# A change to a kernel

A Trainium2 kernel in raw Bass. Each change is traced through the code before it is run; then its result is given, and at the end why.

## The inputs

From the reference program:

~~~python
D_MODEL = 1024
BATCH = 1
SEQ = 512
DEPTH = 2
D_MIX = D_MODEL
D_CONV = D_MIX // 2
CONV_WIDTH = 31
CONV_PAD = CONV_WIDTH // 2
HEAD_DIM = 64
N_Q_HEADS = (D_MIX - D_CONV) // HEAD_DIM
N_KV_HEADS = 2
GQA_GROUP = N_Q_HEADS // N_KV_HEADS
D_ATTN = N_Q_HEADS * HEAD_DIM
D_KV = N_KV_HEADS * HEAD_DIM
D_IN = 2 * D_CONV + D_ATTN + 2 * D_KV
WINDOW = 128
BLOCK = 128
D_FF = 2816
EPS = 1e-6
kernel_name = "hybrid_conformer_conv_swa_alibi_macaron"
_drawn_inputs = setup_inputs
def setup_inputs(seed: int = 0) -> dict:
    key = jax.random.key(seed)
    ks = jax.random.split(key, 24)
    f32 = jnp.float32
    def nrm(k, shape, scale):
        return jax.random.normal(k, shape, f32) * scale
    def gain(k, shape):
        return 1.0 + 0.02 * jax.random.normal(k, shape, f32)
    return {
        "x": jax.random.normal(ks[0], (BATCH, SEQ, D_MODEL), f32),
        "ffn1_norm": gain(ks[1], (DEPTH, D_MODEL)),
        "ffn1_w_gate": nrm(ks[2], (DEPTH, D_MODEL, D_FF), D_MODEL ** -0.5),
        "ffn1_w_up": nrm(ks[3], (DEPTH, D_MODEL, D_FF), D_MODEL ** -0.5),
        "ffn1_w_down": nrm(ks[4], (DEPTH, D_FF, D_MODEL), D_FF ** -0.5),
        "mix_norm": gain(ks[5], (DEPTH, D_MODEL)),
        "w_in": nrm(ks[6], (DEPTH, D_MODEL, D_IN), D_MODEL ** -0.5),
        "conv_w": nrm(ks[7], (DEPTH, CONV_WIDTH, D_CONV), CONV_WIDTH ** -0.5),
        "conv_b": nrm(ks[8], (DEPTH, D_CONV), 0.01),
        "conv_ln_g": gain(ks[9], (DEPTH, D_CONV)),
        "conv_ln_b": nrm(ks[10], (DEPTH, D_CONV), 0.01),
        "attn_sink": nrm(ks[11], (DEPTH, N_Q_HEADS), 0.5),
        "out_norm_conv": gain(ks[12], (DEPTH, D_CONV)),
        "out_norm_attn": gain(ks[13], (DEPTH, D_ATTN)),
        "w_out": nrm(ks[14], (DEPTH, D_MIX, D_MODEL), D_MIX ** -0.5),
        "ffn2_norm": gain(ks[15], (DEPTH, D_MODEL)),
        "ffn2_w_gate": nrm(ks[16], (DEPTH, D_MODEL, D_FF), D_MODEL ** -0.5),
        "ffn2_w_up": nrm(ks[17], (DEPTH, D_MODEL, D_FF), D_MODEL ** -0.5),
        "ffn2_w_down": nrm(ks[18], (DEPTH, D_FF, D_MODEL), D_FF ** -0.5),
        "final_norm": gain(ks[19], (D_MODEL,)),
    }
def setup_inputs(seed=0):
    import zlib
    import numpy as np
    out = dict(_drawn_inputs(seed))
    spreads = {}
    factors = {'ffn1_norm': 4.496,
     'conv_b': 3.895,
     'conv_ln_g': 12.707,
     'conv_ln_b': 27.69,
     'out_norm_conv': 18.704,
     'out_norm_attn': 16.702,
     'ffn2_norm': 7.03,
     'final_norm': 8.002}
    for name, (base, spread) in spreads.items():
        noise = np.random.default_rng([zlib.crc32(name.encode()), seed]).standard_normal(out[name].shape)
        drawn = base * np.exp(spread * noise) if base else spread * noise
        out[name] = __import__('jax').numpy.asarray(drawn.astype(out[name].dtype))
    for name, factor in factors.items():
        out[name] = (out[name] * factor).astype(out[name].dtype)
    return out
~~~

## The kernel

This version passes the check below. Parts that the changes do not touch are left out, as marked.

~~~python
import math
from contextlib import ExitStack
import numpy as np
import concourse.bass as bass
from concourse import mybir
P = 128
D_MODEL, SEQ, DEPTH, D_FF = 1024, 512, 2, 2816
D_CONV, CONV_WIDTH, HEAD_DIM = 512, 31, 64
N_Q_HEADS, N_KV_HEADS = 8, 2
GROUP = N_Q_HEADS // N_KV_HEADS
CONV_PAD = CONV_WIDTH // 2
EPS = 1e-6
MASKED = 1e30
ND = D_MODEL // P
NF = D_FF // P
NC = D_CONV // P
NB = SEQ // P
RING = 4
BANKS = 4
# ... lines 20 to 29 left out
STATS = ["ffn1", "mix", "mean", "var", "attn", "conv", "ffn2"]
ROOTS = [s for s in STATS if s != "mean"]
G_MIX, G_FFN2, G_NEXT = 0, 8, 16
CONV_W = 24
CONV_B = CONV_W + NC * CONV_WIDTH
LN_G, LN_B, G_CONV, G_ATTN = CONV_B + 4, CONV_B + 8, CONV_B + 12, CONV_B + 16
SINK = CONV_B + 20
N_PAR = SINK + N_Q_HEADS
# ... lines 38 to 41 left out
I32 = mybir.dt.int32
def keys_of(b):
    first = max(0, b - 1)
# ... lines 45 to 50 stand in the diff
    turns = [("scores", g, c) for g in range(AHEAD) for c in range(GROUP)]
    for g in range(2 * NB):
        for c in range(GROUP):
            turns.append(("turned", g, c))
            if g + AHEAD < 2 * NB:
# ... lines 56 to 58 left out
ATT_BANKS = 6
N_GROUPS = 2 * NB
N_UNITS = N_GROUPS * GROUP
# ... lines 62 to 68 left out
def encoder(nc, xT, first_gain, params, w_gu, w_down, w_in, w_out, out):
    with ExitStack() as ctx:
        def sb(name, shape, dt=F32, stack=ctx):
            return stack.enter_context(nc.sbuf_tensor(name, shape, dt))
        def sem(name):
            return ctx.enter_context(nc.semaphore(name))
        x = sb("x", [P, ND, SEQ])
        xs_hi = sb("xs_hi", [P, ND, SEQ], F32R)
# ... lines 77 to 81 left out
        sq = sb("sq", [P, SEQ])
        sq_sum = sb("sq_sum", [P, SEQ])
        zero = sb("zero", [P, 1])
        pool_taps = sb("pool_taps", [P, SEQ])
        std = sb("std", [P, SEQ])
        rstd = sb("rstd", [P, SEQ])
        std_token = sb("std_token", [P, NB])
        rstd_token = sb("rstd_token", [P, NB])
        dist = sb("dist", [P, 3 * P])
        ident = sb("ident", [P, P])
        ones = sb("ones", [P, P])
        q_scale = sb("q_scale", [P, NC])
        eps = sb("eps", [P, 1])
        gain0 = sb("gain0", [P, ND])
        par = sb("par", [P, N_PAR])
# ... lines 97 to 106 left out
        with ExitStack() as region:
# ... lines 108 to 117 left out
            v_hi = sb("v_hi", [P, NB, P], F32R, region)
            v_lo = sb("v_lo", [P, NB, P], F32R, region)
            y_attn = sb("y_attn", [P, NC, SEQ], F32, region)
        probs = [prob[:, i] for i in range(2)]
        probs.append(work[:].rearrange("p m n -> p (m n)")[:, 0:GROUP * 3 * P]
                     .rearrange("p (c n) -> p c n", c=GROUP))
# ... lines 124 to 129 stand in the diff
            result = sb("result", [P, ND, SEQ], F32, region)
            dist_int = sb("dist_int", [P, 3 * P], I32, region)
            dist_neg = sb("dist_neg", [P, 3 * P], F32, region)
        x_squares = result
        bank = [ctx.enter_context(nc.psum_tensor(f"bank{i}", [P, SEQ], F32)) for i in range(8)]
        att_bank, side_bank = bank[4:7] + [bank[0], bank[2], bank[3]], bank[7]
        landed = [sem(f"landed{i}") for i in range(RING)]
        gain_landed = sem("gain_landed")
        x_landed = [sem(f"x_landed{i}") for i in range(4)]
        par_landed = sem("par_landed")
        hi_made = sem("hi_made")
        split = sem("split")
# ... lines 142 to 148 left out
        x_made = sem("x_made")
        x_half = sem("x_half")
        x_hi_made = sem("x_hi_made")
# ... lines 152 to 154 left out
        spread = sem("spread")
        rstd_copied = sem("rstd_copied")
        squared = sem("squared")
        sq_added = sem("sq_added")
        stat_made = sem("stat_made")
        std_made = sem("std_made")
        rstd_made = sem("rstd_made")
# ... lines 162 to 190 left out
        y_split = sem("y_split")
        y_squared = sem("y_squared")
        centred = sem("centred")
# ... lines 194 to 200 stand in the diff
        def turn_no(l, n):
            return l * LAYER_TURNS + n
        def stat_no(l, name):
            return l * len(STATS) + STATS.index(name)
        def root_no(l, name):
            return l * len(ROOTS) + ROOTS.index(name)
        def prep_no(l, which):
            return l * 3 + which
# ... lines 209 to 212 left out
        FFNS = [(0, 0, 0, 0, "ffn1"), (FFN_SLOTS + MIX_SLOTS, FFN_TURNS + MIX_TURNS, NF, 2, "ffn2")]
        MIX_S, MIX_T = FFN_SLOTS, FFN_TURNS
        stat_bank = {"attn": side_bank, "mean": att_bank[0], "var": att_bank[1], "conv": att_bank[2]}
        block = ctx.enter_context(nc.Block())
        @block.sync
        def _(sp):
            def load(l, n, r, src, width):
                sp.wait_ge(split, slot_no(l, n) + 1)
                sp.dma_start(stage[:, r, 0:width], src).then_inc(landed[r], 16)
            def ffn_loads(l, which, base):
# ... lines 223 to 226 left out
                if which == 0:
                    sp.wait_ge(x_split, prep_no(l, 0) * ND + ND)
                    sp.dma_start(par[:], params[bass.ds(l, 1)].rearrange("o p n -> p (o n)")).then_inc(par_landed, 16)
                with sp.Fori(0, ND) as m:
# ... lines 231 to 235 left out
            with sp.Fori(0, DEPTH) as l:
                ffn_loads(l, 0, 0)
                for s, (t, *half) in enumerate(IN_SLOTS):
# ... lines 239 to 241 left out
                    load(l, MIX_S + s, s % RING, src, width)
                for s in range(8):
                    src = w_out[bass.ds(l, 1), s].rearrange("o p n -> p (o n)")
# ... lines 245 to 257 stand in the diff
            nc.gpsimd.affine_select(out=ident[:], in_=ident[:], compare_op=ALU.not_equal, fill=1.0, base=0,
                                    pattern=[[-1, P]], channel_multiplier=1).then_inc(consts_p, 1)
            pool.wait_ge(consts_v, 3)
# ... lines 261 to 263 left out
            nc.gpsimd.affine_select(out=dist[:], in_=dist[:], compare_op=ALU.is_ge, fill=MASKED, base=2 * P,
                                    pattern=[[-1, 3 * P]], channel_multiplier=1).then_inc(consts_p, 1)
            def low(l, n, r):
# ... lines 267 to 278 stand in the diff
                    for j in range(4):
                        low(l, base + i * 4 + j + RING, j)
                at = base + 2 * NF
                for j in range(4):
                    low(l, at + RING + j, j)
                add_square(next_prep, 0, first=True)
                with pool.Fori(1, ND - 1) as m:
                    for j in range(4):
                        low(l, at + m * 4 + RING + j, j)
                    add_square(next_prep, m)
                if not last:
                    for j in range(4):
# ... lines 291 to 296 stand in the diff
                add_square(prep_no(l, 0), ND - 1)
                ffn_steps(l, 0, prep_no(l, 1), last=False)
                def mix_low(s):
                    low(l, MIX_S + s + RING, s % RING)
                def add_products(first, count):
                    for n in range(first, first + count):
# ... lines 303 to 308 left out
                        start = zero[:, 0:1].to_broadcast([P, SEQ])
                        nc.gpsimd.tensor_tensor(pool_taps[:], start if t == 0 else pool_taps[:], product[n % 2][:],
                                                ALU.add).then_inc(tap_added, 1)
                def normalise(g):
                    n = keys_of(g // 2)[1] * P
                    for c in range(GROUP // 2, GROUP):
                        unit = probs[g % PROBS][:, c, 0:n]
                        pool.wait_ge(exped, l * N_UNITS + g * GROUP + c + 1)
                        pool.wait_ge(r_den_made, l * N_GROUPS + g + 1)
                        nc.gpsimd.tensor_tensor(unit, unit, r_den[:, g % PROBS, c:c + 1].to_broadcast([P, n]),
                                                ALU.mult).then_inc(normed_p, 1)
# ... lines 320 to 333 left out
                for t in range(12):
                    mix_low(t)
# ... lines 336 to 338 left out
                mix_low(12)
                mix_low(13)
# ... lines 341 to 343 left out
                for g in range(N_GROUPS - 1):
                    normalise(g + 1)
                    add_products(done, P_SPREAD[11 + g])
                    done += P_SPREAD[11 + g]
                    if g == 1:
# ... lines 349 to 359 stand in the diff
                        pool.wait_ge(evicted, turn_no(l, MIX_T + OUT_A_TURN + m) + 1 + BANKS)
                        nc.gpsimd.tensor_tensor(x[:, m, :], x[:, m, :], work[:, m % BANKS, :],
                                                ALU.add).then_inc(x_half, 1)
# ... lines 363 to 373 stand in the diff
                act.wait_ge(landed[r], uses * 16 + 16)
                act.wait_ge(used, slot_no(l, n) + 1)
# ... lines 376 to 386 stand in the diff
                nc.scalar.activation(std[:], source[:], ACT.Sqrt, bias=eps[:], scale=1.0 / count).then_inc(std_made, 1)
            def ffn_steps(l, base, turns, name, last):
                root(l, name, side_bank, D_MODEL)
                with act.Fori(0, NF // 2) as i:
                    for j in range(2):
                        f = i * 2 + j
                        high(l, base + f * 2 + RING, 2 * j, uses_of(l, base // RING + 1 + i, 0))
                        act.wait_ge(evicted, turn_no(l, turns + f * 2) + 1 + BANKS)
                        nc.scalar.activation(work[:, 2 * j, :], work[:, 2 * j, :], ACT.Silu).then_inc(silu_made, 1)
                        high(l, base + f * 2 + 1 + RING, 2 * j + 1, uses_of(l, base // RING + 1 + i, 0))
                at = base + 2 * NF
                def down(m):
                    for j in range(4):
                        high(l, at + m * 4 + RING + j, j, uses_of(l, at // RING + 1 + m, 0))
                with act.Fori(0, ND - 1) as m:
                    down(m)
                if not last:
                    down(ND - 1)
            act.dma_start(gain0[:], first_gain).then_inc(gain_landed, 16)
            for i in range(4):
# ... lines 407 to 417 stand in the diff
                ffn_steps(l, 0, 0, "ffn1", last=False)
                def mix_high(s):
                    high(l, MIX_S + s + RING, s % RING, uses_of(l, (MIX_S + s) // RING + 1, 0))
                def tile_ready(t):
                    act.wait_ge(evicted, turn_no(l, MIX_T + t) + 1 + BANKS)
                def gate_tanh(t):
                    tile_ready(t)
                    nc.scalar.activation(work[:, t % BANKS, :], work[:, t % BANKS, :], ACT.Tanh,
                                         scale=0.5).then_inc(tanh_made, 1)
                def exp_scores(g, c):
# ... lines 428 to 431 left out
                    nc.scalar.activation(unit, unit, ACT.Exp, bias=neg_max[:, g % PROBS, c:c + 1], scale=-1.0,
                                         accum_out=p_sum[:, g % PROBS, c:c + 1]).then_inc(exped, 1)
                def exp_sink(g):
                    act.wait_ge(sink_ready, l * N_GROUPS + g + 1)
                    nc.scalar.activation(sink_exp[:, g % PROBS, :], sink_arg[:, g % PROBS, :], ACT.Exp).then_inc(sink_exped, 1)
                def normalise(g):
                    act.wait_ge(r_den_made, l * N_GROUPS + g + 1)
                    act.wait_ge(exped, l * N_UNITS + g * GROUP + GROUP)
                    for c in range(GROUP // 2):
                        unit = probs[g % PROBS][:, c, 0:keys_of(g // 2)[1] * P]
                        nc.scalar.activation(unit, unit, ACT.Copy, scale=r_den[:, g % PROBS, c:c + 1]).then_inc(normed_a, 1)
                def products(first, count):
                    for n in range(first, first + count):
# ... lines 445 to 449 left out
                        nc.scalar.activation(product[n % 2][:], glu[:, c, t:t + SEQ], ACT.Copy,
                                             scale=par[:, at:at + 1]).then_inc(tap_product, 1)
                def turned_high(g, c):
                    n = keys_of(g // 2)[1]
                    act.wait_ge(turned, l * N_UNITS + g * GROUP + c + 1)
                    if g >= 2 and c == 0:
                        act.wait_ge(o_made, l * N_GROUPS + g - 1)
                    src = att_bank[ATT["turned", g, c] % ATT_BANKS][:, 0:n * P].rearrange("p (k q) -> p k q", q=P)
                    nc.scalar.activation(pt_hi[:, g % 2, 0:n, c, :], src, ACT.Copy).then_inc(pt_hi_made, 1)
                root(l, "mix", side_bank, D_MODEL)
                done = 0
                for t in range(12):
# ... lines 462 to 465 left out
                    elif name == "k":
                        tile_ready(t)
                        nc.scalar.activation(k_hi[:], work[:, t % BANKS, :], ACT.Copy).then_inc(qk_hi, 1)
                    elif name[0] == "q":
                        c = int(name[1])
                        tile_ready(t)
                        nc.scalar.activation(q_hi[:, c, :], work[:, t % BANKS, :], ACT.Copy).then_inc(qk_hi, 1)
                        if c == 0:
                            act.wait_ge(v_turned, l + 1)
                            nc.scalar.activation(v_hi[:].rearrange("p b d -> p (b d)"), side_bank[:],
                                                 ACT.Copy).then_inc(v_hi_made, 1)
# ... lines 477 to 495 left out
                for g in range(N_GROUPS):
                    p = P_SPREAD[11 + g] if g + 1 < N_GROUPS else 0
                    for c in range(GROUP):
                        turned_high(g, c)
                        if c and g + AHEAD < N_GROUPS:
                            exp_scores(g + AHEAD, c - 1)
                        elif c == 0 and g and g + 1 < N_GROUPS:
                            exp_scores(g + 1, GROUP - 1)
                            exp_sink(g + 1)
                        if c == 2 and g + 1 < N_GROUPS:
                            normalise(g + 1)
# ... lines 507 to 516 stand in the diff
                    nc.scalar.activation(std_token[:], source[:, 0:NB], ACT.Sqrt, bias=eps[:],
                                         scale=1.0 / D_CONV).then_inc(std_made, 1)
                def square_channels(c):
                    act.wait_ge(centred, l * NC + c + 1)
                    nc.scalar.activation(channel_squares[:, c, :], y_conv[:, c, :], ACT.Square).then_inc(y_squared, 1)
                def high_attention(c):
                    nc.scalar.activation(xs_hi[:, c, :], y_attn[:, c, :], ACT.Copy,
                                         scale=par[:, G_ATTN + c:G_ATTN + c + 1]).then_inc(y_hi_made, 1)
                square_channels(0)
                square_channels(1)
                act.wait_ge(o_evicted, l * N_GROUPS + N_GROUPS)
                high_attention(0)
                high_attention(1)
                square_channels(2)
                high_attention(2)
                high_attention(3)
# ... lines 533 to 539 stand in the diff
                    act.wait_ge(ln_scaled, l * NC + c + 1)
                    nc.scalar.activation(y_conv[:, c, :], y_conv[:, c, :], ACT.Silu,
                                         bias=par[:, LN_B + c:LN_B + c + 1],
                                         scale=par[:, LN_G + c:LN_G + c + 1]).then_inc(ln_silu, 1)
                    act.wait_ge(ln_silu, l * NC + c + 1)
                    nc.scalar.activation(y_hi[:, c, :], y_conv[:, c, :], ACT.Copy,
                                         scale=par[:, G_CONV + c:G_CONV + c + 1]).then_inc(y_hi_made, 1)
                mix_high(17)
                for c in range(NC):
                    nc.scalar.activation(squares[:, c, :], y_conv[:, c, :], ACT.Square).then_inc(y_squared, 1)
# ... lines 550 to 562 stand in the diff
            dve.sem_inc(rstd_made, 1)
            nc.vector.memset(ones[:], 1.0).then_inc(consts_v, 1)
            dve.wait_ge(consts_p, 1)
            nc.vector.tensor_copy(dist[:], dist_int[:]).then_inc(consts_v, 1)
            dve.wait_ge(consts_v, 2)
            nc.vector.tensor_scalar(dist_neg[:], dist[:], -1.0, None, ALU.mult)
            nc.vector.memset(eps[:], EPS)
# ... lines 570 to 577 left out
            def split_x(prep, m, gain, gain_at):
                dve.wait_ge(x_hi_made, prep * ND + m + 1)
# ... lines 580 to 582 left out
            def recip(l, name, to=rstd):
                dve.wait_ge(std_made, root_no(l, name) + 1)
                nc.vector.reciprocal(to[:], std[:]).then_inc(rstd_made, 1)
            def rstd_ready(l, name):
                dve.wait_ge(rstd_made, root_no(l, name) + 2)
            def tile_summed(l, slot):
                dve.wait_ge(used, slot_no(l, slot) + 1 + RING)
            def scale_tile(b, w, inc=1):
                nc.vector.tensor_tensor(work[:, w, :], bank[b][:], rstd[:], ALU.mult).then_inc(evicted, inc)
            def own(l, turn):
                dve.wait_ge(evicted, turn_no(l, turn) + 1 + BANKS)
            def ffn_steps(l, base, turns, h_base, prep, name, gain_at):
                recip(l, name)
                with dve.Fori(0, NF // 2) as i:
                    rstd_ready(l, name)
                    for j in range(2):
# ... lines 599 to 605 left out
                        nc.vector.tensor_tensor(work[:, 2 * j + 1, :], work[:, 2 * j, :], work[:, 2 * j + 1, :],
                                                ALU.mult).then_inc(h_made, 1)
                        dve.wait_ge(h_made, h_no + 1)
                        nc.vector.tensor_scalar(chunk(h_hi, f), work[:, 2 * j + 1, :], 1.0, None,
                                                ALU.mult).then_inc(h_hi_made, 1)
# ... lines 611 to 613 left out
                with dve.Fori(0, ND // 4) as i:
                    dve.wait_ge(par_landed, l * 16 + 16)
                    for j in range(4):
                        m = i * 4 + j
                        tile_summed(l, base + 2 * NF + m * 4 + 3)
                        nc.vector.scalar_tensor_tensor(chunk(x, m), bank[j][:], 0.5, chunk(x, m), ALU.mult,
                                                       ALU.add).then_inc(evicted, 1)
                        own(l, turns + 2 * NF + m)
                        high_x(m, par, gain_at)
                        split_x(prep, m, par, gain_at)
                        dve.wait_ge(sq_added, prep * ND + m)
                        nc.vector.tensor_tensor(sq[:], chunk(x, m), chunk(x, m), ALU.mult).then_inc(squared, 1)
            def high_x(m, gain, gain_at):
                nc.vector.tensor_scalar(chunk(xs_hi, m), chunk(x, m), column(gain, gain_at + m), None,
                                        ALU.mult).then_inc(x_hi_made, 1)
            dve.wait_ge(gain_landed, 16)
            for m in range(ND):
                if m % 2 == 0:
# ... lines 632 to 637 stand in the diff
                    dve.wait_ge(sq_added, m)
                nc.vector.tensor_tensor(sq_sum[:], x_squares[:, 0, :] if m == 1 else sq_sum[:], x_squares[:, m, :],
                                        ALU.add).then_inc(sq_added, 2 if m == 1 else 1)
            with dve.Fori(0, DEPTH) as l:
                ffn_steps(l, 0, 0, 0, prep_no(l, 1), "ffn1", G_MIX)
# ... lines 643 to 646 left out
                def tile(t, inc=1):
                    in_summed(t)
                    if IN_TILES[t][0] == "a":
                        nc.vector.scalar_tensor_tensor(work[:, t % BANKS, :], bank[t % BANKS][:], 0.5, rstd[:],
                                                       ALU.mult, ALU.mult).then_inc(evicted, inc)
# ... lines 652 to 658 left out
                def gate(c):
# ... lines 660 to 662 left out
                    nc.vector.scalar_tensor_tensor(glu[:, c, CONV_PAD:CONV_PAD + SEQ], work[:, tg % BANKS, :], 1.0,
                                                   work[:, ta % BANKS, :], ALU.add, ALU.mult).then_inc(glu_made, 1)
                def taps(first, count):
                    for n in range(first, first + count):
# ... lines 667 to 681 left out
                        elif t == 1:
                            nc.vector.tensor_scalar(into, h, w, None, ALU.mult).then_inc(tapped, 1)
                        else:
                            nc.vector.scalar_tensor_tensor(into, h, w, into, ALU.mult, ALU.add).then_inc(tapped, 1)
# ... lines 686 to 695 left out
                def bias_scores(g, c, first_tap, n_taps):
                    b, kv = divmod(g, 2)
                    first, n = keys_of(b)
# ... lines 699 to 719 left out
                def denominators(g):
                    dve.wait_ge(sink_exped, l * N_GROUPS + g + 1)
# ... lines 722 to 724 left out
                    dve.wait_ge(den_made, l * N_GROUPS + g + 1)
                    nc.vector.reciprocal(r_den[:, g % PROBS, :], den[:, g % PROBS, :]).then_inc(r_den_made, 1)
# ... lines 727 to 732 left out
                def evict_o(g):
                    b, kv = divmod(g, 2)
                    rows = slice(HEAD_DIM * kv, HEAD_DIM * (kv + 1))
                    dve.wait_ge(o_made, l * N_GROUPS + g + 1)
                    nc.vector.tensor_copy(y_attn[rows, :, b * P:(b + 1) * P],
                                          side_bank[rows, :].rearrange("p (c q) -> p c q", q=P)).then_inc(o_evicted, 1)
                nc.vector.memset(glu[:, :, 0:CONV_PAD], 0.0).then_inc(padded, 1)
                nc.vector.memset(glu[:, :, CONV_PAD + SEQ:], 0.0).then_inc(padded, 1)
                nc.vector.tensor_scalar(neg_sink[:], par[:, SINK:SINK + N_Q_HEADS], -1.0, None,
                                        ALU.mult).then_inc(neg_sink_made, 1)
# ... lines 743 to 750 left out
                for t in range(2, 12):
                    name = IN_TILES[t]
                    if name[0] == "q":
                        c = int(name[1])
                        in_summed(t)
                        nc.vector.scalar_tensor_tensor(work[:, t % BANKS, :], bank[t % BANKS][:], q_scale[:, c:c + 1],
                                                       rstd[:], ALU.mult, ALU.mult).then_inc(evicted, 1)
# ... lines 758 to 804 left out
                def token_recip(name):
                    dve.wait_ge(std_made, root_no(l, name) + 1)
                    nc.vector.reciprocal(rstd_token[:], std_token[:]).then_inc(rstd_made, 1)
                def take_rstd(n, name):
                    dve.wait_ge(spread, l * 3 + 2 + n)
                    nc.vector.tensor_copy(rstd[:], stat_bank[name][:]).then_inc(rstd_copied, 1)
                    dve.wait_ge(rstd_copied, l * 2 + n + 1)
# ... lines 812 to 816 left out
                def centre(c):
                    nc.vector.scalar_tensor_tensor(y_conv[:, c, :], stat_bank["mean"][:], -1.0 / D_CONV,
                                                   y_conv[:, c, :], ALU.mult, ALU.add).then_inc(centred, 1)
# ... lines 820 to 824 left out
                def scale_channels(c):
                    dve.wait_ge(y_squared, l * 3 * NC + c + 1)
                    nc.vector.tensor_tensor(y_conv[:, c, :], y_conv[:, c, :], stat_bank["var"][:],
                                            ALU.mult).then_inc(ln_scaled, 1)
                dve.wait_ge(stat_made, stat_no(l, "mean") + 1)
# ... lines 830 to 839 left out
                dve.wait_ge(spread, l * 3 + 1)
# ... lines 841 to 859 left out
                for m in range(ND):
# ... lines 861 to 865 left out
                    nc.vector.tensor_tensor(x[:, m, :], x[:, m, :], work[:, m % BANKS, :],
                                            ALU.add).then_inc(x_made, 1)
                    if m:
                        dve.wait_ge(x_made, l * ND + m)
                        split_x(prep_no(l, 2), m - 1, par, G_FFN2)
# ... lines 871 to 881 stand in the diff
            def triple(to, wh, wl, mh, ml, first, last):
                nc.tensor.matmul(to, wh, mh, start=first, stop=False)
                nc.tensor.matmul(to, wh, ml, start=False, stop=False)
                return nc.tensor.matmul(to, wl, mh, start=False, stop=last)
# ... lines 886 to 888 left out
            def take(l, n):
                pe.wait_ge(split, slot_no(l, n) + 1 + RING)
            def open_bank(l, turn):
                pe.wait_ge(evicted, turn_no(l, turn) + 1)
# ... lines 893 to 898 stand in the diff
                if first == 0:
                    open_bank(l, turn)
                for k in range(first, end):
                    if prep is not None:
                        pe.wait_ge(x_split, prep * ND + k + 1)
                    last = triple(bank[b][:], *weights(r, k - first), xs_hi[:, k, :], xs_lo[:, k, :], k == 0,
                                  k == ND - 1)
                last.then_inc(used, 1)
            def ffn_steps(l, base, turns, h_base, prep, name):
                for j in range(4):
                    model_tile(l, base + j, j, turns + j, j, prep if j == 0 else None)
# ... lines 910 to 914 left out
                with pe.Fori(0, ND // 4) as i:
                    for j in range(4):
# ... lines 917 to 919 left out
                        for s, count in enumerate(DOWN):
                            take(l, base + 2 * NF + (i * 4 + j) * 4 + s)
                            pe.wait_ge(h_split, l * 2 * NF + h_base + f + count)
                            for k in range(count):
                                last = triple(bank[j][:], *weights(s, k), h_hi[:, f, :], h_lo[:, f, :], f == 0,
                                              f == NF - 1)
                                f += 1
                            last.then_inc(used, 1)
            pe.wait_ge(consts_v, 1)
            pe.wait_ge(consts_p, 3)
            with pe.Fori(0, DEPTH) as l:
                ffn_steps(l, 0, 0, 0, prep_no(l, 0), "ffn1")
# ... lines 932 to 936 left out
                def scores(g, c):
                    b, kv = divmod(g, 2)
                    first, n = keys_of(b)
# ... lines 940 to 942 left out
                    to = att_bank[k % ATT_BANKS][:, 0:n * P]
# ... lines 944 to 951 left out
                def turn_weights(g, c):
# ... lines 953 to 955 left out
                    pe.wait_ge(normed_a if c < half else normed_p, (l * N_GROUPS + g) * half + c % half + 1)
                    pe.wait_ge(att_freed, l * len(ATT) + k - ATT_BANKS + 1)
                    for i in range(n):
                        last = nc.tensor.transpose(att_bank[k % ATT_BANKS][:, i * P:(i + 1) * P],
                                                   probs[g % PROBS][:, c, i * P:(i + 1) * P], ident[:])
                    last.then_inc(turned, 1)
                def weigh_values(g):
                    first, n = keys_of(g // 2)
                    pe.wait_ge(att_freed, l * len(ATT) + ATT["turned", g, GROUP - 1] + 1)
                    if g:
                        pe.wait_ge(o_evicted, l * N_GROUPS + g)
                    for i in range(n):
                        mh = pt_hi[:, g % 2, i, :, :].rearrange("p c q -> p (c q)")
                        ml = pt_lo[:, g % 2, i, :, :].rearrange("p c q -> p (c q)")
                        last = triple(side_bank[:], v_hi[:, first + i, :], v_lo[:, first + i, :], mh, ml, i == 0,
                                      i == n - 1)
                    last.then_inc(o_made, 1)
                def out_tiles(first_slot, first_turn, hi, lo, done, between):
                    for m in range(ND):
# ... lines 975 to 978 left out
                        for c in range(NC):
                            if m == 0:
                                pe.wait_ge(y_split, l * 2 * NC + done + c + 1)
                            last = triple(bank[m % BANKS][:], *weights(s % RING, 4 * (m % 2) + c),
                                          hi[:, c, :], lo[:, c, :], c == 0, c == NC - 1)
                            if c == NC - 1:
                                last.then_inc(used if m % 2 else half_used, 1)
                            if (m, c) in between:
# ... lines 987 to 1003 stand in the diff
                    in_tile(t)
                pe.wait_ge(evicted, turn_no(l, MIX_T + IN_TILES.index("v")) + 1 + BANKS)
                pe.wait_ge(std_made, root_no(l, "mix") + 1)
                for b in range(NB):
                    last = nc.tensor.transpose(side_bank[:, b * P:(b + 1) * P],
                                               work[:, IN_TILES.index("v") % BANKS, b * P:(b + 1) * P], ident[:])
                last.then_inc(v_turned, 1)
# ... lines 1011 to 1025 left out
                for g in range(N_GROUPS):
                    for c in range(GROUP):
                        turn_weights(g, c)
                        if g + AHEAD < N_GROUPS:
# ... lines 1030 to 1033 left out
                nc.tensor.matmul(stat_bank["mean"][:], ones[:], channel_sum[:], start=True,
                                 stop=True).then_inc(stat_made, 1)
                weigh_values(N_GROUPS - 1)
                out_tiles(16, OUT_A_TURN, xs_hi, xs_lo, 0,
# ... lines 1038 to 1040 left out
                           (2, 3): lambda: spread_factors(1, "attn")})
                out_tiles(20, OUT_C_TURN, y_hi, y_lo, NC,
                          {(0, 1): lambda: token_statistic(2, "conv", squares),
# ... lines 1044 to 1050 stand in the diff
    *lead, k, n = w.shape
    w = w.reshape(*lead, k // P, P, n // n_out, n_out)
    d = len(lead)
# ... lines 1054 to 1059 left out
def kernel(**inputs):
# ... lines 1061 to 1064 left out
    conv_w = a["conv_w"].transpose(0, 2, 1).reshape(DEPTH, NC, P, CONV_WIDTH).transpose(0, 2, 1, 3)
# ... lines 1066 to 1073 left out
        both = np.stack([tiles_of(a[f"{ffn}_w_gate"], P), tiles_of(a[f"{ffn}_w_up"], P)], axis=2)
# ... lines 1075 to 1102 left out
~~~

## The check

Each version is built for the chip and then run in the instruction-level simulator with its race detector on. The run must end, and the outputs must be finite and agree with the reference within bounds. A version can fail by a data race, a semaphore race, a deadlock, NaN or inf, wrong values, a read of memory that it has not written, or a refusal by the build. The simulator fills memory that was never written with NaN and refuses most reads of bytes that still belong to an earlier tile.

## Change 1, to the kernel above

~~~diff
--- before.py
+++ after.py
@@ -45,6 +45,7 @@
     return first, min(NB, b + 2) - first
 def slope(kv, c):
     return 2.0 ** (-8.0 * (kv * GROUP + c + 1) / N_Q_HEADS)
+FINAL_SPLIT = 5
 AHEAD = 2
 PROBS = AHEAD + 1
 def attention_turns():
@@ -124,6 +125,7 @@
         channel_squares = work
         squares = prob[:].rearrange("p a c n -> p (a c n)")[:, 0:NC * SEQ].rearrange("p (c n) -> p c n", c=NC)
         product = [sq, sq_sum]
+        x_square = [sq, pool_taps]
         channel_sum = rstd
         y_hi, y_lo = q_hi, q_lo
         with ExitStack() as region:
@@ -194,7 +196,9 @@
         ln_scaled = sem("ln_scaled")
         ln_silu = sem("ln_silu")
         neg_sink_made = sem("neg_sink_made")
-        result_made = sem("result_made")
+        gained = sem("gained")
+        result_v = sem("result_v")
+        result_p = sem("result_p")
         stored = sem("stored")
         def slot_no(l, n):
             return l * LAYER_SLOTS + n
@@ -245,13 +249,16 @@
                     load(l, MIX_S + 16 + s, s % RING, src, 8 * P)
                 ffn_loads(l, 1, FFN_SLOTS + MIX_SLOTS)
             out_v = out.rearrange("(k p) n -> p k n", p=P)
-            for m in range(ND):
-                sp.wait_ge(result_made, m + 1)
+            for m in [0, 1, FINAL_SPLIT, 2, 3, FINAL_SPLIT + 1, 4, FINAL_SPLIT + 2]:
+                if m < FINAL_SPLIT:
+                    sp.wait_ge(result_v, m + 1)
+                else:
+                    sp.wait_ge(result_p, m - FINAL_SPLIT + 1)
                 sp.dma_start(out_v[:, m, :], result[:, m, :]).then_inc(stored, 16)
             sp.wait_ge(stored, 16 * ND)
         @block.gpsimd
         def _(pool):
-            pool.sem_inc(split, RING)
+            pool.sem_inc(split, 1)
             nc.gpsimd.iota(dist_int[:], pattern=[[-1, 3 * P]], base=P, channel_multiplier=1).then_inc(consts_p, 1)
             nc.gpsimd.memset(ident[:], 0.0).then_inc(consts_p, 1)
             pool.wait_ge(consts_p, 2)
@@ -267,12 +274,12 @@
                 pool.wait_ge(hi_made, slot_no(l, n) + 1)
                 nc.gpsimd.tensor_tensor(w_lo[:, r, :], stage[:, r, :], w_hi[:, r, :].bitcast(F32),
                                         ALU.subtract).then_inc(split, 1)
-            def add_square(prep, m, first=False):
+            def add_square(prep, m, first=False, of=sq):
                 pool.wait_ge(squared, prep * ND + m + 1)
                 if not first:
                     pool.wait_ge(sq_added, prep * ND + m)
                 start = zero[:, 0:1].to_broadcast([P, SEQ])
-                nc.gpsimd.tensor_tensor(sq_sum[:], start if first else sq_sum[:], sq[:],
+                nc.gpsimd.tensor_tensor(sq_sum[:], start if first else sq_sum[:], of[:],
                                         ALU.add).then_inc(sq_added, 1)
             def ffn_steps(l, base, next_prep, last):
                 with pool.Fori(0, NF // 2) as i:
@@ -291,6 +298,8 @@
                         low(l, at + ND * 4 + j, j)
                     add_square(next_prep, ND - 1)
             pool.wait_ge(small_made, 1)
+            pool.wait_ge(x_landed[1], 16)
+            pool.sem_inc(split, RING - 1)
             with pool.Fori(0, DEPTH) as l:
                 for j in range(RING):
                     low(l, j, j)
@@ -349,11 +358,11 @@
                         add_channel(1)
                     elif g == 4:
                         add_channel(2)
-                mix_low(14)
                 add_channel(3)
-                mix_low(15)
                 add_squares(0, channel_squares)
                 add_squares(1, squares)
+                mix_low(14)
+                mix_low(15)
                 for s in range(4):
                     low(l, MIX_S + 16 + s + RING, s % RING)
                     for m in (2 * s, 2 * s + 1):
@@ -363,11 +372,15 @@
                     if s == 1:
                         add_squares(2, squares)
                 for s in range(4):
+                    for m in (2 * s, 2 * s + 1):
+                        add_square(prep_no(l, 2), m, first=m == 0, of=x_square[m % 2])
                     low(l, MIX_S + 20 + s + RING, s % RING)
-                    for m in (2 * s, 2 * s + 1):
-                        add_square(prep_no(l, 2), m, first=m == 0)
                 ffn_steps(l, FFN_SLOTS + MIX_SLOTS, prep_no(l, 3), last=True)
             add_square(prep_no(DEPTH, 0), ND - 1)
+            pool.wait_ge(rstd_copied, DEPTH * 2 + 1)
+            for m in range(FINAL_SPLIT, ND):
+                pool.wait_ge(gained, m + 1)
+                nc.gpsimd.tensor_tensor(result[:, m, :], result[:, m, :], rstd[:], ALU.mult).then_inc(result_p, 1)
         @block.scalar
         def _(act):
             def high(l, n, r, uses):
@@ -376,11 +389,6 @@
                 nc.scalar.activation(w_hi[:, r, :], stage[:, r, :], ACT.Copy).then_inc(hi_made, 1)
             def uses_of(l, n, r):
                 return l * (LAYER_SLOTS // RING) + n
-            def prepare(prep, m, gain, gain_at):
-                nc.scalar.activation(xs_hi[:, m, :], x[:, m, :], ACT.Copy,
-                                     scale=gain[:, gain_at + m:gain_at + m + 1]).then_inc(x_hi_made, 1)
-                act.wait_ge(sq_added, prep * ND + m)
-                nc.scalar.activation(sq[:], x[:, m, :], ACT.Square).then_inc(squared, 1)
             def root(l, name, source, count):
                 act.wait_ge(stat_made, stat_no(l, name) + 1)
                 act.wait_ge(rstd_made, root_no(l, name) + 1)
@@ -407,11 +415,6 @@
                 act.dma_start(x[:, 2 * i:2 * i + 2, :],
                               xT.rearrange("(k p) n -> p k n", p=P)[:, 2 * i:2 * i + 2, :]).then_inc(x_landed[i], 16)
             act.wait_ge(small_made, 1)
-            for m in range(ND):
-                if m % 2 == 0:
-                    act.wait_ge(x_landed[m // 2], 16)
-                to = x_squares[:, m, :] if m < ND - 1 else sq[:]
-                nc.scalar.activation(to, x[:, m, :], ACT.Square).then_inc(squared, 1)
             with act.Fori(0, DEPTH) as l:
                 for j in range(RING):
                     high(l, j, j, uses_of(l, 0, 0))
@@ -507,10 +510,6 @@
                         elif p:
                             products(done, 1)
                             done += 1
-                        if (g, c) == (N_GROUPS - 2, 3):
-                            mix_high(14)
-                        elif (g, c) == (N_GROUPS - 1, 1):
-                            mix_high(15)
                 def token_root(name, source):
                     act.wait_ge(stat_made, stat_no(l, name) + 1)
                     act.wait_ge(rstd_made, root_no(l, name) + 1)
@@ -533,7 +532,9 @@
                 square_channels(3)
                 for c in range(NC):
                     nc.scalar.activation(squares[:, c, :], y_attn[:, c, :], ACT.Square).then_inc(y_squared, 1)
+                mix_high(14)
                 token_root("var", stat_bank["var"])
+                mix_high(15)
                 mix_high(16)
                 token_root("attn", stat_bank["attn"])
                 for c in range(NC):
@@ -550,13 +551,18 @@
                 mix_high(18)
                 token_root("conv", stat_bank["conv"])
                 mix_high(19)
-                for s in range(20, 24):
-                    mix_high(s)
-                    for m in (2 * (s - 20), 2 * (s - 20) + 1):
-                        act.wait_ge(x_made, l * ND + m + 1)
-                        prepare(prep_no(l, 2), m, par, G_FFN2)
+                for m in range(ND):
+                    act.wait_ge(x_made, l * ND + m + 1)
+                    nc.scalar.activation(xs_hi[:, m, :], x[:, m, :], ACT.Copy,
+                                         scale=par[:, G_FFN2 + m:G_FFN2 + m + 1]).then_inc(x_hi_made, 1)
+                    act.wait_ge(sq_added, prep_no(l, 2) * ND + max(m - 1, 0))
+                    nc.scalar.activation(x_square[m % 2][:], x[:, m, :], ACT.Square).then_inc(squared, 1)
+                    if m % 2:
+                        mix_high(20 + m // 2)
                 ffn_steps(l, FFN_SLOTS + MIX_SLOTS, FFN_TURNS + MIX_TURNS, "ffn2", last=True)
-            root(DEPTH, "ffn1", side_bank, D_MODEL)
+            act.wait_ge(stat_made, stat_no(DEPTH, "ffn1") + 1)
+            nc.scalar.activation(std_token[:], side_bank[:, 0:NB], ACT.Sqrt, bias=eps[:],
+                                 scale=1.0 / D_MODEL).then_inc(std_made, 1)
         @block.vector
         def _(dve):
             dve.sem_inc(evicted, BANKS)
@@ -632,6 +638,9 @@
                     dve.wait_ge(x_landed[m // 2], 16)
                 high_x(m, gain0, 0)
                 split_x(0, m, gain0, 0)
+            for m in range(ND):
+                to = x_squares[:, m, :] if m < ND - 1 else sq[:]
+                nc.vector.tensor_tensor(to, x[:, m, :], x[:, m, :], ALU.mult).then_inc(squared, 1)
             for m in range(1, ND - 1):
                 dve.wait_ge(squared, m + 1)
                 if m > 1:
@@ -871,11 +880,17 @@
                 dve.wait_ge(x_made, l * ND + ND)
                 split_x(prep_no(l, 2), ND - 1, par, G_FFN2)
                 ffn_steps(l, FFN_SLOTS + MIX_SLOTS, FFN_TURNS + MIX_TURNS, NF, prep_no(l, 3), "ffn2", G_NEXT)
-            recip(DEPTH, "ffn1")
-            rstd_ready(DEPTH, "ffn1")
             for m in range(ND):
-                nc.vector.scalar_tensor_tensor(result[:, m, :], x[:, m, :], par[:, G_NEXT + m:G_NEXT + m + 1],
-                                               rstd[:], ALU.mult, ALU.mult).then_inc(result_made, 1)
+                nc.vector.tensor_scalar(result[:, m, :], x[:, m, :], par[:, G_NEXT + m:G_NEXT + m + 1], None,
+                                        ALU.mult).then_inc(gained, 1)
+            dve.wait_ge(std_made, root_no(DEPTH, "ffn1") + 1)
+            nc.vector.reciprocal(rstd_token[:], std_token[:]).then_inc(rstd_made, 1)
+            dve.wait_ge(spread, DEPTH * 3 + 1)
+            nc.vector.tensor_copy(rstd[:], side_bank[:]).then_inc(rstd_copied, 1)
+            dve.wait_ge(rstd_copied, DEPTH * 2 + 1)
+            for m in range(FINAL_SPLIT):
+                dve.wait_ge(gained, m + 1)
+                nc.vector.tensor_tensor(result[:, m, :], result[:, m, :], rstd[:], ALU.mult).then_inc(result_v, 1)
         @block.tensor
         def _(pe):
             pe.sem_inc(used, RING)
@@ -893,6 +908,16 @@
             def statistic(l, name):
                 pe.wait_ge(sq_added, l * 3 * ND + {"ffn1": ND, "mix": 2 * ND, "ffn2": 3 * ND}[name])
                 nc.tensor.matmul(side_bank[:], ones[:], sq_sum[:], start=True, stop=True).then_inc(stat_made, 1)
+            def sum_tokens(to, of):
+                for b in range(NB):
+                    last = nc.tensor.matmul(to[:, b:b + 1], of[:, b * P:(b + 1) * P], ones[:, 0:1],
+                                            start=True, stop=True)
+                last.then_inc(stat_made, 1)
+            def spread_tokens(to):
+                for b in range(NB):
+                    last = nc.tensor.matmul(to[:, b * P:(b + 1) * P], rstd_token[:, b:b + 1].to_broadcast([P, P]),
+                                            ident[:], start=True, stop=True)
+                last.then_inc(spread, 1)
             def model_tile(l, n, r, turn, b, prep=None, part=(0, ND)):
                 first, end = part
                 take(l, n)
@@ -987,17 +1012,10 @@
                                 between[m, c]()
                 def token_statistic(n, name, of):
                     pe.wait_ge(squares_added, (l * 3 + n + 1) * (NC - 1))
-                    for b in range(NB):
-                        last = nc.tensor.matmul(stat_bank[name][:, b:b + 1], of[:, 0, b * P:(b + 1) * P],
-                                                ones[:, 0:1], start=True, stop=True)
-                    last.then_inc(stat_made, 1)
+                    sum_tokens(stat_bank[name], of[:, 0, :])
                 def spread_factors(n, name):
                     pe.wait_ge(rstd_made, root_no(l, name) + 2)
-                    for b in range(NB):
-                        last = nc.tensor.matmul(stat_bank[name][:, b * P:(b + 1) * P],
-                                                rstd_token[:, b:b + 1].to_broadcast([P, P]), ident[:],
-                                                start=True, stop=True)
-                    last.then_inc(spread, 1)
+                    spread_tokens(stat_bank[name])
                 in_tile(0)
                 statistic(l, "mix")
                 for t in range(1, 9):
@@ -1044,7 +1062,9 @@
                            (1, 1): lambda: spread_factors(2, "conv")})
                 ffn_steps(l, FFN_SLOTS + MIX_SLOTS, FFN_TURNS + MIX_TURNS, NF, prep_no(l, 2), "ffn2")
             pe.wait_ge(sq_added, (DEPTH * 3 + 1) * ND)
-            nc.tensor.matmul(side_bank[:], ones[:], sq_sum[:], start=True, stop=True).then_inc(stat_made, 1)
+            sum_tokens(side_bank, sq_sum[:])
+            pe.wait_ge(rstd_made, root_no(DEPTH, "ffn1") + 2)
+            spread_tokens(side_bank)
 def by_partition(v):
     return v.reshape(v.shape[0], -1, P).transpose(0, 2, 1)
 def tiles_of(w, n_out):
~~~

### Trace

1. The hunks, in order.
- `FINAL_SPLIT = 5`; `x_square = [sq, pool_taps]`; semaphores `gained`, `result_v`, `result_p` replace `result_made`.
- SP stores `result` chunks in the order 0, 1, 5, 2, 3, 6, 4, 7.
- Pool's initial credit on `split` drops from 4 to 1.
- `add_square` takes a source `of`.
- Pool adds the other 3 credits to `split` after `x_landed[1]`.
- Pool: `mix_low(14)`, `mix_low(15)` move behind two `add_squares`; the last loop adds squares before `low` and reads `x_square[m % 2]`; a new tail multiplies `result[:, 5:8]` by `rstd`.
- ACT: `prepare` and the opening squares go; `mix_high(14)`, `mix_high(15)` move later; a new loop writes `xs_hi` and `x_square`; the last root writes `std_token` from `side_bank[:, 0:NB]`.
- DVE: opening squares into `x_squares` and `sq`; a new tail on `result`, `rstd_token`, `rstd`.
- PE: `sum_tokens` and `spread_tokens` are factored out; the tail uses both on `side_bank`.

2. The `split` credits. A load of slot n waits `split >= n + 1`; PE's `take` waits `split >= n + 1 + RING`. Can the count now be met early? Pool gives 1, then `sem_inc(split, RING - 1)`, total 4, before the first `low`. After `low` n the value is 4 + n + 1, so `take(0, 0)` at 5 still means `low` 0 is done. Slot 0 loads at once, slots 1 to 3 after the jump from 1 to 4. Waits for 2, 3 and 4 are all met by that one increment, and no `low` is issued ahead of it. `x_landed[1]` comes from an ACT DMA that waits on nothing printed, so no cycle forms.

3. The opening squares on DVE. Every x chunk was awaited in the loop above (`dve.wait_ge(x_landed[m // 2], 16)`). `squared` runs 1 to 8. The adds wait `dve.wait_ge(squared, m + 1)` for m = 1 to 6, covering the same-engine read. They raise `sq_added` by 2 + 5 = 7. Pool's `add_square(prep_no(0, 0), 7)` waits `squared >= 8` and `sq_added >= 7`, reads `sq`, written at m = 7, and makes 8, the value `statistic` needs. The removed ACT block takes its `x_landed` waits along; ACT's next read of `x` is behind `x_made`. `result` shares a region with `dist_int` and `dist_neg` as separate tensors. Which tensors of another region it overlays is left out. Both inputs start at partition 0, legal for VectorE.

4. The double-buffered squares, layer 0, base 16. Entering, `sq_added` is 16 and `squared` is 16.
- m = 0: ACT waits 16, writes `sq`; the earlier reader is the add that made 16.
- m = 1: waits 16, writes `pool_taps`.
- m = 2: waits 17, add 0 done, so `sq` is free.
- m = 3: waits 18, add 1 done, so `pool_taps` is free.
- m = 7: waits 22, add 5 done.
Pool's add m waits `squared >= 16 + m + 1` and, but for m = 0, `sq_added >= 16 + m`, and ends at 24 = 3 × ND. Does the m = 1 write hit the earlier reader of `pool_taps`? That reader is in left-out lines. ACT has by then passed `centred` and `ln_scaled`, which follow the finished convolution, and `x_made`. `product` aliases `sq` and `sq_sum`; those uses end before the same waits. In layer 1 Pool rewrites `pool_taps` at t == 0; its own read at add 7 was signalled as `sq_added` 24, awaited by Pool's next adds (25 and up). DVE's next write of `sq` waits `sq_added >= 24 + m`, later than add 6.

5. Deadlock in the last mix loop. ACT order: squares 0, 1, `mix_high(20)`, squares 2, 3, `mix_high(21)`. Pool order: adds 0, 1, `low` of slot MIX_S + 24, adds 2, 3. Square 2 needs add 0, which needs only square 0. `mix_high(20)` needs `used` for slot 20; `x_made` for m = 1 needs `out_tiles(20, ...)` to finish that slot, whose `low` (16 + 0 + RING) sits in Pool's earlier loop. Slot 23's `low` is there too, at s = 3. Each wait points backwards.

6. The moved `mix_high(14)`, `(15)` and `mix_low(14)`, `(15)`. They prepare slots 18 and 19, needed by `out_tiles(16, ...)` at m = 4 and m = 6. `mix_high(14)` waits `used` for slot 14, an input slot consumed before attention ends. Its load needs `split` from `mix_low(10)`. Pool's two `add_squares` need ACT's eight squares, all issued before `mix_high(14)`. `token_root("var")` needs PE's statistic placed in `between`; the last printed key is (2, 3), inside slot 17, and the others are left out. At m up to 3 only slots 16 and 17 are needed, made by `mix_low(12)` and `(13)`. `mix_high(16)` waits for slot 16 used, which precedes. The order 14, 15, 16 on ACT and Pool is kept, so `hi_made` and `split` count as before.

7. The tail on PE and ACT. PE waits `sq_added >= 56`, then `sum_tokens` writes columns 0 to 3 of `side_bank`, each with `start=True`, so each overwrites. The Trainium skill, "PSUM — Partial Sum Buffer", states that such a matmul clears bits and leaves other columns' data. The last reader of the bank is ACT's "ffn2" root, ahead of the `recip` that all of ffn2 depends on. `stat_made` reaches 15 = 14 + 1. ACT's root drops the wait `rstd_made >= 13`. Is `std_token` still being read? Its last reader is `token_recip("conv")`; ACT's "ffn2" root waited `rstd_made >= root_no(1, "ffn2") + 1` = 12, which is 1 + 11 reciprocals, the eleventh being that one. That wait closes it.

8. The tail on DVE. `std_made >= 13`, then the reciprocal makes `rstd_made` 14 (1 + 12 + 1), and PE waits 12 + 2 = 14. That chain also puts ACT's bank read before the spread writes. `spread` is 3 per layer, so 7 is the new one; `rstd_copied` is 2 per layer, so 5. The copy into `rstd` follows ffn2's `scale_tile` reads, separated by the `own` waits on `evicted`. The spread gives out[p, j] = `rstd_token[j, b]`, the factor of token b·128 + j, matching `sum_tokens`. The gain step reads `x` chunks awaited by `own`, and `par` of layer 1. (x · gain) · rstd equals the former product.

9. The final multiplies and stores. `gained >= m + 1` orders each read after its write, on DVE and Pool. Pool waits `rstd_copied >= 5`, uses only SBUF operands and chunks 5 to 7; DVE has 0 to 4. `result_v` reaches 5, `result_p` 3; each has one incrementing engine. The eight stores cover every m once, and `stored` ends at 128.

10. Weighing. No printed line shows a fault; counts agree at each new wait. The riskiest new access is ACT's write of `pool_taps`, closed within the loop by `act.wait_ge(sq_added, prep_no(l, 2) * ND + max(m - 1, 0))` and against the convolution by the `x_made` wait. Next come the split credit on `split` and the moved slots 18 and 19. The version should pass.

Verdict before the run: it passes the check (chance of passing: 77 in 100).

### Result

The version passed the check.

## Why change 1 passed

A near version failed with a data race:

~~~text
PsumBankConflict: PSUM bank conflict (core 0): DVE READ(bank7) and the earlier Activation READ(bank7) both use PSUM bank 7, partitions 0-31, and nothing orders them: the earlier instruction is Activation instruction #823 and engine DVE is only synchronized with Activation instructions through #822.
Prior Instruction I-2667 : ACT Activation wait:S[spread]>=7 out=[dt.float32@rstd_set:[[512, 128], [1, 512]]] in=[dt.float32@bank7_set:[[512, 128], [1, 512]], 0, 1, 0] func=ActivationFunctionType.Copy  update:S[rstd_copied]++1
[cut]
~~~

From that version to this one:

~~~diff
--- before.py
+++ after.py
@@ -564,6 +564,4 @@
             nc.scalar.activation(std_token[:], side_bank[:, 0:NB], ACT.Sqrt, bias=eps[:],
                                  scale=1.0 / D_MODEL).then_inc(std_made, 1)
-            act.wait_ge(spread, DEPTH * 3 + 1)
-            nc.scalar.activation(rstd[:], side_bank[:], ACT.Copy).then_inc(rstd_copied, 1)
         @block.vector
         def _(dve):
@@ -889,7 +887,9 @@
             nc.vector.reciprocal(rstd_token[:], std_token[:]).then_inc(rstd_made, 1)
             dve.wait_ge(spread, DEPTH * 3 + 1)
+            nc.vector.tensor_copy(rstd[:], side_bank[:]).then_inc(rstd_copied, 1)
+            dve.wait_ge(rstd_copied, DEPTH * 2 + 1)
             for m in range(FINAL_SPLIT):
                 dve.wait_ge(gained, m + 1)
-                nc.vector.tensor_tensor(result[:, m, :], result[:, m, :], side_bank[:], ALU.mult).then_inc(result_v, 1)
+                nc.vector.tensor_tensor(result[:, m, :], result[:, m, :], rstd[:], ALU.mult).then_inc(result_v, 1)
         @block.tensor
         def _(pe):
~~~

The riskiest place is the new tail, where `spread_tokens(side_bank)` leaves the final factors in PSUM bank 7 and two engines need them. After `dve.wait_ge(spread, DEPTH * 3 + 1)`, the count 7, only DVE reads the bank, once: `nc.vector.tensor_copy(rstd[:], side_bank[:]).then_inc(rstd_copied, 1)`. DVE and Pool then wait `rstd_copied >= DEPTH * 2 + 1` = 5 and multiply by the SBUF copy `rstd[:]`. ACT's earlier read of `side_bank[:, 0:NB]` is ordered ahead through `std_made` 13, `rstd_made` 14 and `spread` 7.

In the near version ACT made the copy (I-2667, waiting `spread >= 7`, reading `bank7`), while DVE multiplied straight from `side_bank[:]`. Both waited on the same `spread` count and DVE had no wait on that copy's `rstd_copied` count, so it was synchronized only through Activation #822, one short of the copy, #823. The message names the copy and a DVE read; that read is likely the `tensor_tensor` on `result`.

The rule comes from the Trainium skill, "PSUM — Partial Sum Buffer": two engines on one bank and quadrant at once collide, reads against reads included, with an error status and wrong data. The message agrees with it. Neither version was run on a chip here.

The trace in hindsight. The forecast was right. Steps 7 and 8 decided it: the chain `std_made` 13, `rstd_made` 14, `spread` 7, `rstd_copied` 5 recounts correctly and orders ACT's bank read, the spread writes and DVE's copy. No step's conclusion is found false. Step 4's m = 0 line is incomplete: the add that made 16 is not the last earlier reader of `sq`, since the tap adds read it later as `product[0]`, which the step covers only in its sentence on aliasing. The trace did not name the second reader of bank 7 as a risk; step 10 ranked `pool_taps` first. Steps 3, 4 and 6 rested on left-out lines: the region overlay of `result`, the earlier reader of `pool_taps`, and the `between` key of the "var" statistic. Step 5 took `x_made`'s wait from left-out lines too. The pass settles these doubts for the simulator.

To carry over. When a PSUM result at a kernel's tail is shared out among engines, list every reader of that bank after the producer's semaphore: two engines waiting on the same count are not ordered against each other, and ScalarE and VectorE reads of one bank and quadrant at the same time collide.
